# A change to a kernel

A Trainium2 kernel in raw Bass. Each change is traced through the code before it is run; then its result is given, and at the end why.

## The inputs

From the reference program:

~~~python
D_MODEL = 1024
BATCH = 1
SEQ = 1024
DEPTH = 2
GRID_W = 64
CTX_LEN = 256
HEAD_DIM = 64
CONV_W = 256
CONV_GROUPS = 4
CONV_K = 3
RET_HEADS = 6
RET_W = RET_HEADS * HEAD_DIM
NA_HEADS = 6
NA_W = NA_HEADS * HEAD_DIM
MIX_W = CONV_W + RET_W + NA_W
RET_CHUNK = 128
WIN_H = 8
WIN_W = 16
ROPE_BASE = 10000.0
LN_EPS = 1e-5
DEEPNORM_ALPHA = (2 * DEPTH) ** 0.25
DEEPNORM_BETA = (8 * DEPTH) ** -0.25
PROJ_SPLITS = (RET_W, RET_W, NA_W, NA_W,
               RET_W, RET_W, NA_W, NA_W,
               CONV_W, CONV_W, CONV_W, CONV_W)
PROJ_W = sum(PROJ_SPLITS)
KV_W = 2 * RET_W + 2 * NA_W
F32 = jnp.float32
DEPTH_2 = 1
POOL_WINDOWS = (2, 4, 8, 16)
POOL_GROUPS = len(POOL_WINDOWS)
POOL_WIDTH = D_MODEL // 2
POOL_GROUP_DIM = POOL_WIDTH // POOL_GROUPS
RNN_WIDTH = D_MODEL
RNN_HEADS = 16
RNN_HEAD_DIM = RNN_WIDTH // RNN_HEADS
RNN_CONV = 4
LRU_C = 8.0
D_FF = 3 * D_MODEL
FFN_CONV = 3
PLE_DIM = 256
N_BRANCH = 2
RMS_EPS = 1e-6
IN_POOL = POOL_WIDTH
IN_RNN_X = RNN_WIDTH
def setup_inputs(seed=0):
    out = dict(first_inputs(seed))
    for name, value in second_inputs(seed + 1).items():
        if name != "x":
            out[name + "_2"] = value
    return out
def setup_inputs(seed=0):
    import zlib
    import numpy as np
    out = dict(_drawn_inputs(seed))
    spreads = {}
    factors = {'ctx': 3.256,
     'b_mod': 8.0,
     'conv_b': 51.425,
     'na_rpb': 64.0,
     'ln_g': 3.363,
     'b_rg_gates_2': 46.684,
     'ffn_conv_b_2': 5.164,
     'g_ple_gate_2': 22.815,
     'g_ple_post_2': 11.574,
     'ln_b': 7.24,
     'g_mix_pre_2': 3.297,
     'g_mix_post_2': 3.754,
     'pool_scale_2': 4.236,
     'conv_b_2': 2.668,
     'g_ffn_pre_2': 2.691,
     'g_ffn_post_2': 3.88}
    for name, (base, spread) in spreads.items():
        noise = np.random.default_rng([zlib.crc32(name.encode()), seed]).standard_normal(out[name].shape)
        drawn = base * np.exp(spread * noise) if base else spread * noise
        out[name] = __import__('jax').numpy.asarray(drawn.astype(out[name].dtype))
    for name, factor in factors.items():
        out[name] = (out[name] * factor).astype(out[name].dtype)
    return out
~~~

## The kernel

This version passes the check below. Parts that the changes do not touch are left out, as marked.

~~~python
from contextlib import ExitStack
import numpy as np
import concourse.bass as bass
from concourse import mybir
F32 = mybir.dt.float32
F32R = mybir.dt.float32r
ALU = mybir.AluOpType
ACT = mybir.ActivationFunctionType
AX = mybir.AxisListType
P = 128
D = 1024
KD = D // P
SEQ = 1024
CTX = 256
T1 = CTX + SEQ
NT = T1 // P
NC = CTX // P
HD = 64
PAIRS = 3
# ... lines 20 to 28 stand in the diff
MASKED = -1e30
FF_GROUPS, FF_CHUNKS = 3, 8
L_SLABS = 40
G_RET, G_NA, G_CONV, G_OUT = 0, 12, 24, 32
G_RNN = 2 * L_SLABS
G_RMIX = G_RNN + 16
G_POOL = G_RMIX + 16
G_PMIX = G_POOL + 4
# ... lines 37 to 52 left out
VEC = {}
# ... lines 54 to 66 left out
    TEMPS[_name] = _at
    _at += 8
OUT_TILES = [[(0, 2), (2, 4), (6, 4)], [(2, 2), (4, 3), (7, 3)]]
BACK = [1, 0] + list(range(NT - 1, NC, -1))
# ... lines 71 to 76 stand in the diff
    def count(self):
        return self.n if self.j is None else self.j * self.per + (self.n + self.m)
    def step(self, ins):
        ins.then_inc(self.sem, 1)
        if self.j is None:
            self.n += 1
        else:
            self.m += 1
    def link(self, ins):
        self.step(ins)
        self.eng.wait_ge(self.sem, self.count())
    def enter(self, j, per):
        self.j, self.per, self.m = j, per, 0
    def leave(self, turns):
        assert self.m == self.per, (self.m, self.per)
        self.n += turns * self.per
        self.j = None
def build_kernel(nc, xT, cT, modw, vecs, mats, ropes, rets, bias, s8, s4, s2, rgw, poolw, pooltab, pT, outT):
    V, A, T, G = nc.vector, nc.scalar, nc.tensor, nc.gpsimd
    with ExitStack() as ctx:
        arena = ctx.enter_context(nc.sbuf_tensor("arena", [P, 53208], F32))
        base = 229344 - 53208 * 4
        def at(name, word, shape, dt=F32):
            size = int(np.prod(shape[1:]))
            assert word + size <= 53208, name
            return nc.alloc_sbuf_tensor_at(name, shape, dt, offset=base + 4 * word)
        W_A, W_B, W_C = 0, 2 * KD * T1, 3 * KD * T1
# ... lines 104 to 108 left out
        Y = at("Y", W_B, [P, KD, T1])
        QK = at("QK", W_C, [P, 6, T1])
        Vt = at("Vt", W_C + 6 * T1, [P, NT, 3 * P])
        W_CT = W_C + 6 * T1 + NT * 3 * P
# ... lines 113 to 121 left out
        dtmp = at("dtmp", W_CT + 2304, [P, 6, P])
        qw = [at("qw0", W_CT + 2304, [P, 2, 4 * P]), at("qw1", W_B + 1024, [P, 2, 4 * P])]
        kw = at("kw", W_B, [P, 2, NT, P])
        W_YNA = W_B + 5 * T1
        VT = at("VT", W_YNA, [P, 3, T1])
# ... lines 127 to 137 stand in the diff
        xin = at("xin", W_C, [P, KD, T1])
        stage = at("stage", W_C + 8 * T1, [P, 3, T1])
        y_sum = stage[:, 2, :]
# ... lines 141 to 173 left out
        st = at("st", w + 232, [P, 2, 8])
# ... lines 175 to 177 left out
        ident, ones, blk = cm[:, 0, :], cm[:, 1, :], cm[:, 2, :]
        def vcol(name, i, n=1):
            o, size = VEC[name]
            assert i + n <= size
            return vec[:, o + i:o + i + n]
        ps = ctx.enter_context(nc.psum_tensor("ps", [P, 8 * 512], F32))
        BANK = 512
        x_saved = nc.dram_tensor("x_saved", [KD, P, T1], F32).ap()
        sems = {}
        def sem(name):
            sems[name] = ctx.enter_context(nc.semaphore(name))
            return sems[name]
        raw_loaded = [sem("raw_loaded0"), sem("raw_loaded1")]
        zero_set = sem("zero_set")
        hi_done, split_done = sem("hi_done"), sem("split_done")
        slab_done, evac_done = sem("slab_done"), sem("evac_done")
        const_in, x_in, mod_in = sem("const_in"), [sem(f"x_in{i}") for i in range(4)], [sem(f"mod_in{i}") for i in range(8)]
        modring_in = [sem("modring_in0"), sem("modring_in1")]
        cact_ready, mod_used = sem("cact_ready"), sem("mod_used")
        sp_tmp, sp_hi, sp_lo = sem("sp_tmp"), sem("sp_hi"), sem("sp_lo")
        dve_step, act_step = sem("dve_step"), sem("act_step")
        tab_in, rot_ready, rope_done = sem("tab_in"), sem("rot_ready"), sem("rope_done")
        vt_ready, vt_used = sem("vt_ready"), sem("vt_used")
        kt_ready, kt_used = sem("kt_ready"), sem("kt_used")
        lg_ready, dtab, wtab = sem("lg_ready"), sem("dtab"), sem("wtab")
        u_ready, state_ready = sem("u_ready"), sem("state_ready")
        qw_ready = sem("qw_ready")
        sc_ready, sd_ready, o_ready, o_used = sem("sc_ready"), sem("sd_ready"), sem("o_ready"), sem("o_used")
# ... lines 206 to 216 stand in the diff
                                                               sem("std_ready"))
        diff_ready, xn_ready = sem("diff_ready"), sem("xn_ready")
        sq_added, y_added = sem("sq_added"), sem("y_added")
        rnn_xc, rnn_gates, rnn_act, rnn_m2, rnn_mult = (sem("rnn_xc"), sem("rnn_gates"), sem("rnn_act"),
                                                                  sem("rnn_m2"), sem("rnn_mult"))
        mix_used, pool_d, pool_ps = sem("mix_used"), sem("pool_d"), sem("pool_ps")
        ff_conv, ff_gelu, acc_used, out_ready, out_done = (sem("ff_conv"), sem("ff_gelu"),
# ... lines 224 to 234 stand in the diff
                sp.dma_start(raw[s][:, :k * P], array[bass.ds(place, 1)].rearrange("a p n -> p (a n)"))\
                    .then_inc(raw_loaded[s], 16)
            for i in range(0, 8, 2):
                sp.dma_start(modfirst[:, 2 * i:2 * i + 2, :], modw[2 * i:2 * i + 2].rearrange("a p n -> p a n"))\
                    .then_inc(mod_in[i], 16)
            load(0, 0, s8, 0, KD)
            load(1, 1, s8, 1, KD)
# ... lines 242 to 248 stand in the diff
                        sp.wait_ge(split_done, j * 2 + (g0 + s - 1))
                        load(None, s, array, j * step + place, k)
            for n in range(KD):
                sp.wait_ge(out_ready, n + 1)
                sp.dma_start(outT[n], B2[:, n, :]).then_inc(out_done, 16)
            sp.wait_ge(out_done, 16 * KD)
        @block.gpsimd
        def _(pool):
# ... lines 257 to 259 left out
            def split(s, k, g):
                n = k * P
                G.tensor_tensor(w_hi[s][:, :n], raw[s][:, :n], zero.to_broadcast([P, n]), ALU.add).then_inc(hi_done, 1)
# ... lines 263 to 265 left out
            def weighted_queries(l):
                pool.wait_ge(wtab, l + 1)
                for p in range(PAIRS):
                    q = o_groups(l, p)
                    for i, (n0, cnt) in enumerate(OUT_TILES[l]):
                        if i == 1:
                            pool.wait_ge(u_ready, 2 * (3 * l + p) + 2)
                        elif q + i:
                            pool.wait_ge(o_ready, q + (1 if i else 0))
                        qs = QK[:, 3 + p, n0 * P:(n0 + cnt) * P].rearrange("p (t f) -> p t f", f=P)
                        for d in range(2):
# ... lines 277 to 283 stand in the diff
                        split(s, KD, s)
                lo = 1 if g0 == 0 else 0
                with pool.Fori(lo, pairs) as j:
                    for s, k in ((0, k0), (1, k1)):
                        g = j * 2 + (g0 + s)
                        pool.wait_ge(raw_loaded[s], j * 16 + (8 * g0 + 16))
                        pool.wait_ge(slab_done, g - 1)
# ... lines 291 to 293 left out
        FULL = [(0, 0, 512), (512, 512, 512), (1024, 1024, 256)]
        XONLY = [(CTX, 0, 512), (CTX + 512, 512, 512)]
        XPART = [(CTX, CTX, 512 - CTX), (512, 512, 512), (1024, 1024, 256)]
# ... lines 297 to 301 left out
        def _(pe):
            def slab(g, s, hi, lo, k_n, segs, slot, ready=None, first=False, between=None):
# ... lines 304 to 307 left out
                for k in range(k_n):
                    if ready is not None:
                        pe.wait_ge(sp_lo, ready + k + 1)
                    kk = slice(k * P, (k + 1) * P)
                    for wt, xx, n in ((w_hi, hi, 0), (w_hi, lo, 1), (w_lo, hi, 2)):
                        for t0, c0, size in segs:
                            last = T.matmul(ps[:, o + c0:o + c0 + size], wt[s][:, kk], xx[:, k, t0:t0 + size],
# ... lines 315 to 339 left out
            for l in range(2):
# ... lines 341 to 425 left out
                for p in range(PAIRS):
# ... lines 427 to 430 left out
                    for d in range(2):
                        for x, n in enumerate(BACK if d else range(NT - 1)):
                            b = 3 * d * BANK + x * P
                            last = T.matmul(ps[:, b:b + P], kw[:, d, n, :], Vt[:, n, p * P:(p + 1) * P],
# ... lines 435 to 462 left out
                slab(g0 + G_NA + 6, 0, h_hi, h_lo, KD, part, 3)
                pe.wait_ge(evac_done, g0 + G_NA + 6)
                transpose_values(18 * l + 9)
                slab(g0 + G_NA + 7, 1, h_hi, h_lo, KD, part, 3)
                with pe.Fori(1, 3) as j:
# ... lines 468 to 538 stand in the diff
                            if k == 1:
                                pe.wait_ge(evac_done, j * 2 + (g0 + G_CONV + s))
                            if k in (1, 3, 5):
# ... lines 542 to 547 left out
                pe.wait_ge(evac_done, g0 + L_SLABS)
                pe.wait_ge(y_added, l + 1)
                for t0, c0, size in segs:
                    last = T.matmul(ps[:, c0:c0 + size], ones, y_sum[:, t0:t0 + size], start=True, stop=True)
                last.then_inc(stat_ready, 1)
                for k in range(KD):
                    pe.wait_ge(stat_sq, 8 * l + k + 1)
                    for t0, c0, size in segs:
                        last = T.matmul(ps[:, 3 * BANK + c0:3 * BANK + c0 + size], ones, stage[:, k % 2, t0:t0 + size],
# ... lines 557 to 559 left out
            def sumsq(base_k):
                for k in range(KD):
                    sq = T2[:, k % 2, :] if base_k == 16 else C2[:, 8 + k, :]
                    pe.wait_ge(stat_sq, {16: 16, 25: 32, 34: 48}[base_k] + k + 1)
                    for t0, c0, size in SEC:
                        last = T.matmul(ps[:, 4 * BANK + c0:4 * BANK + c0 + size], ones, sq[:, t0:t0 + size],
                                        start=(k == 0), stop=(k == KD - 1))
                    last.then_inc(stat_used, 1)
            def sumsq_added(m, total):
                pe.wait_ge(sq_added, m)
                for t0, c0, size in SEC:
                    last = T.matmul(ps[:, 4 * BANK + c0:4 * BANK + c0 + size], ones, total[:, t0:t0 + size],
# ... lines 572 to 622 left out
        def _(act):
# ... lines 624 to 648 left out
            for l in range(2):
# ... lines 650 to 657 left out
                def evac_part(g, dst, func=ACT.Copy, scale=1.0):
                    evac(g, dst[:, skip:], T1 - skip, 3, func, scale, skip)
# ... lines 660 to 695 left out
                A.activation(gch[:], lgl[:, 12:18], ACT.Exp, scale=float(P)).then_inc(wtab, 1)
                evac_values(18 * l)
                for p in range(PAIRS):
                    for i, (n0, cnt) in enumerate(OUT_TILES[l]):
                        act.wait_ge(o_ready, o_groups(l, p) + i + 1)
                        b = (i % 2) * BANK
# ... lines 702 to 712 stand in the diff
                        if HN_AT[l][u] == 8:
                            taken(0, QK)
                        act.wait_ge(hn_diff, c + 1)
                        A.activation(hn_tmp[:, 0, c0:c0 + size],
                                     QK[:, bass.ds(j + 3, 1), c0:c0 + size].rearrange("p a n -> p (a n)"), ACT.Square)\
                            .then_inc(hn_sq, 1)
                        if HN_AT[l][u] == 6:
                            taken(0, QK)
                        act.wait_ge(hn_var, c + 1)
# ... lines 722 to 800 stand in the diff
                            act.wait_ge(mod_used, MOD_FIRST + 8 + m - 5)
                        act.dma_start(modring6[:, m % 6, :], modw[MOD_FIRST + 8 + m]).then_inc(mod_in[m % 6], 16)
                for m in range(6):
# ... lines 804 to 813 left out
                cs = xcols(l)
# ... lines 815 to 836 left out
                if l == 0:
                    for k in range(KD):
                        act.wait_ge(sp_tmp, TEMPS["h1"] + k + 1)
                        A.activation(h_hi[:, k, :], xin[:, k, :], ACT.Copy).then_inc(sp_hi, 1)
                        own.link(A.activation(Y[:, k, :], Y[:, k, :], ACT.Identity, scale=vcol("lng0", k),
                                              bias=vcol("lnb0", k)))
# ... lines 843 to 968 left out
        def _(dve):
# ... lines 970 to 1021 left out
            for l in range(2):
# ... lines 1023 to 1041 left out
                V.tensor_scalar(wk[:, 0:6], lgl[:, 0:6], vcol("cols", 0), None, ALU.mult)
                V.tensor_scalar(wk[:, 6:12], lgl[:, 6:12], vcol("cols", 1), None, ALU.mult).then_inc(dtab, 1)
# ... lines 1044 to 1048 left out
                for p in range(PAIRS):
# ... lines 1050 to 1063 left out
                    def decayed(i):
# ... lines 1065 to 1068 left out
                        for a in range(2):
                            b = (6 + a) * BANK
                            last = V.tensor_tensor(SD[i % 2][:, a, :cnt * P].rearrange("p (t f) -> p t f", f=P),
# ... lines 1072 to 1075 left out
                    for d in range(2):
                        dve.wait_ge(u_ready, 2 * (3 * l + p) + d + 1)
                        for x in range(NT - 1):
                            for a in range(2):
# ... lines 1080 to 1083 left out
                                else:
                                    ins = V.scalar_tensor_tensor(ST[r, d, x, r], ST[r, d, x - 1, r],
# ... lines 1086 to 1096 left out
                with dve.Fori(0, PAIRS) as j:
                    own.enter(j, 2 * nu)
                    for u, (c0, size) in enumerate(HN_SEGS[l]):
                        c = j * nu + (9 * l + u)
                        o = QK[:, bass.ds(j + 3, 1), c0:c0 + size].rearrange("p a n -> p (a n)")
                        y = Y[:, bass.ds(j + 2, 1), c0:c0 + size].rearrange("p a n -> p (a n)")
                        dve.wait_ge(hn_mean, c + 1)
                        V.tensor_tensor(o, o, ps[:, 6 * BANK:6 * BANK + size], ALU.subtract).then_inc(hn_diff, 1)
                        dve.wait_ge(hn_std, c + 1)
                        own.link(V.reciprocal(hn_tmp[:, 1, c0:c0 + size], hn_tmp[:, 1, c0:c0 + size]))
# ... lines 1107 to 1170 stand in the diff
                    dve.wait_ge(evac_done, ge + 2)
                    if c == 0:
                        if l == 0:
# ... lines 1174 to 1202 left out
                for n in range(KD):
# ... lines 1204 to 1206 left out
                    if n:
                        dve.wait_ge(xn_ready, 8 * l + n + 1)
                        ins = V.tensor_tensor(y_sum[:, cs], Y[:, 0, cs] if n == 1 else y_sum[:, cs], Y[:, n, cs], ALU.add)
# ... lines 1210 to 1372 left out
def constants():
    f = np.float32
    ident = np.eye(P, dtype=f)
# ... lines 1376 to 1392 left out
    row, col = (t // GRID_W).astype(f), (t % GRID_W).astype(f)
# ... lines 1394 to 1396 left out
    for g in range(4):
        tab[g] = 1.0 / np.minimum(np.arange(16) + 1, 2 << g)
    pooltab = np.tile(tab.reshape(1, 64), (P, 1))
    cols = np.stack([P - 1 - i, i], 1).astype(f)
    eps = np.tile(np.array([[LN_EPS, RMS_EPS]], f), (P, 1))
# ... lines 1402 to 1423 stand in the diff
    a = {k: np.asarray(v) for k, v in inputs.items()}
    mats, rets, ropes, pooltab, cols, eps = constants()
    xall = np.concatenate([a["ctx"][0], a["x"][0]], 0)
    xT = xall.T.reshape(KD, P, T1)
# ... lines 1428 to 1453 left out
    parts = []
# ... lines 1455 to 1470 left out
    s8 = np.concatenate(parts)
# ... lines 1472 to 1484 left out
    for name, v in arrays.items():
        v = np.ascontiguousarray(v)
        ins[name] = v
        args.append(nc.dram_tensor(name, v.shape, F32, kind="ExternalInput").ap())
    args.append(nc.dram_tensor("outT", (KD, P, SEQ), F32, kind="ExternalOutput").ap())
# ... lines 1490 to 1493 left out
~~~

## The check

Each version is built for the chip and then run in the instruction-level simulator with its race detector on. The run must end, and the outputs must be finite and agree with the reference within bounds. A version can fail by a data race, a semaphore race, a deadlock, NaN or inf, wrong values, a read of memory that it has not written, or a refusal by the build. The simulator fills memory that was never written with NaN and refuses most reads of bytes that still belong to an earlier tile.

## Change 1, to the kernel above

~~~diff
--- before.py
+++ after.py
@@ -20,9 +20,9 @@
 GRID_W, WIN_H, WIN_W = 64, 8, 16
 ROWS = SEQ // GRID_W
 QT = SEQ // P
-KEYT = 5
-LOC = KEYT * P
+LOC = 3 * P
 KEYS = LOC + CTX
+BLK_W = P // ROWS
 ALPHA = 4.0 ** 0.25
 LN_EPS, RMS_EPS = 1e-5, 1e-6
 LRU_C = 8.0
@@ -71,6 +71,21 @@
 STATE_AT = [lambda n: n - 1, lambda n: 0 if n == 0 else NT - n]
 def o_groups(layer, pair):
     return 3 * (3 * layer + pair)
+def key_blocks(t, a):
+    if t >= QT:
+        return [(x, LOC + x * P if a == 0 else x * P) for x in range(NC)]
+    tiles = [NC + b for b in range(max(t - 1, 0), min(t + 2, QT))]
+    if a == 0:
+        return ([(n, LOC - (len(tiles) - x) * P) for x, n in enumerate(tiles)]
+                + [(x, LOC + x * P) for x in range(NC)])
+    return [(x, x * P) for x in range(NC)] + [(n, CTX + x * P) for x, n in enumerate(tiles)]
+def key_span(t, a):
+    cols = [c for _, c in key_blocks(t, a)]
+    return min(cols), max(cols) + P
+def turned_blocks(t):
+    return [(a, n, c) for a in range(2) for n, c in key_blocks(t, a)]
+def turned_groups(t):
+    return -(-len(turned_blocks(t)) // 4)
 class Chain:
     def __init__(self, eng, sem):
         self.eng, self.sem, self.n, self.j, self.per, self.m = eng, sem, 0, None, 0, 0
@@ -127,11 +142,10 @@
         ST = at("ST", W_YNA, [P, 2, NT, P])
         SD = [at("SD0", W_YNA + 2 * T1, [P, 2, 4 * P]), at("SD1", W_B, [P, 2, 4 * P])]
         hn_tmp = at("hn_tmp", W_B, [P, 2, T1])
-        biasb = at("biasb", W_CT, [P, 2, 2, LOC])
-        Sb = [at("Sb0", W_CT + 4 * LOC, [P, KEYS]), at("Sb1", W_B + KEYS, [P, KEYS])]
-        PT = at("PT", W_B, [P, KEYS])
-        QZ = at("QZ", W_B + 2 * KEYS, [P, 2, 2, P])
-        OS = at("OS", W_B + 2 * KEYS + 512, [P, 2, P])
+        B_SLOT = 2 * LOC + CTX
+        biasb = at("biasb", W_CT, [P, 2, B_SLOT])
+        PT = at("PT", W_CT + 2 * B_SLOT, [P, 2 * KEYS])
+        Sb = at("Sb", W_B, [P, 2, 2, KEYS])
         ev = at("ev", W_C, [P, 4, T1])
         convu = at("convu", W_C + 4 * T1, [P, T1 + 4])
         convo = at("convo", W_C + 5 * T1 + 8, [P, T1 + 2])
@@ -206,11 +220,10 @@
         hn_mean, hn_diff, hn_sq, hn_var, hn_std, hn_done = (sem("hn_mean"), sem("hn_diff"), sem("hn_sq"),
                                                             sem("hn_var"), sem("hn_std"), sem("hn_done"))
         bias_in = [sem("bias_in0"), sem("bias_in1")]
-        qz_ready, s_ready, nm_ready = sem("qz_ready"), sem("s_ready"), sem("nm_ready")
+        s_ready, nm_ready = sem("s_ready"), sem("nm_ready")
         p_ready, pt_ready, pt_dve, pt_act = sem("p_ready"), sem("pt_ready"), sem("pt_dve"), sem("pt_act")
-        rinv_ready, pv_ready, os_ready, ot_ready, ot_used = (sem("rinv_ready"), sem("pv_ready"), sem("os_ready"),
-                                                             sem("ot_ready"), sem("ot_used"))
-        qz_clear = sem("qz_clear")
+        rinv_ready, pv_ready, y_used = sem("rinv_ready"), sem("pv_ready"), sem("y_used")
+        ctx_clear = sem("ctx_clear")
         conv_done = sem("conv_done")
         xr_in, xs_out = sem("xr_in"), sem("xs_out")
         stat_sq, stat_used, stat_ready, std_ready = (sem("stat_sq"), sem("stat_used"), sem("stat_ready"),
@@ -224,11 +237,30 @@
                                                                     sem("acc_used"), sem("out_ready"), sem("out_done"))
         block = ctx.enter_context(nc.Block())
         CUTS = (0, 14, L_SLABS + 14, G_PMIX)
-        RUNS = [(g, (CUTS[i + 1] - g) // 2, (s8, g, 2), (s8, g + 1, 2), KD, KD) for i, g in enumerate(CUTS[:3])] + [
+        BIAS_CUTS = (0, G_CONV + 4, L_SLABS + G_CONV + 4, G_PMIX)
+        def runs(cuts):
+            return [(g, (cuts[i + 1] - g) // 2, (s8, g, 2), (s8, g + 1, 2), KD, KD) for i, g in enumerate(cuts[:3])] + [
                 (G_PMIX, 8, (s8, S8_GP, 1), (s4, 0, 1), KD, 4),
                 (G_WO, 40, (s8, S8_WO, 2), (s8, S8_WO + 1, 2), KD, KD),
                 (G_PLEP, 4, (s2, 0, 2), (s2, 1, 2), 2, 2),
                 (G_PLEG, 4, (s8, S8_PLEG, 2), (s8, S8_PLEG + 1, 2), KD, KD)]
+        def na_tiles(l):
+            return QT + (NC if l == 0 else 0)
+        def na_unit(l, j, t):
+            return (0 if l == 0 else PAIRS * na_tiles(0)) + j * na_tiles(l) + t
+        def groups_before(l, j, t):
+            whole = [sum(turned_groups(x) for x in range(na_tiles(m))) for m in range(2)]
+            return (0 if l == 0 else PAIRS * whole[0]) + j * whole[l] + sum(turned_groups(x) for x in range(t))
+        def act_groups_before(l, j, t):
+            whole = [sum((turned_groups(x) + 1) // 2 for x in range(na_tiles(m))) for m in range(2)]
+            return (0 if l == 0 else PAIRS * whole[0]) + j * whole[l] + sum((turned_groups(x) + 1) // 2 for x in range(t))
+        def bias_number(l, j, t):
+            return (PAIRS * l + j) * QT + t
+        def load_bias(eng, l, j, t):
+            b = bias_number(l, j, t)
+            eng.dma_start(biasb[:, b % 2, :], bias[b]).then_inc(bias_in[b % 2], 16)
+        def by_blocks(x):
+            return x.rearrange("p (b r c) -> p r b c", r=ROWS, c=BLK_W)
         @block.sync
         def _(sp):
             def load(g, s, array, place, k):
@@ -242,7 +274,19 @@
             for i in range(0, 4, 2):
                 sp.dma_start(Y[:, 2 * i:2 * i + 2, :], xT[2 * i:2 * i + 2].rearrange("k p t -> p k t"))\
                     .then_inc(x_in[i], 16)
-            for g0, pairs, a0, a1, k0, k1 in RUNS:
+            def biases(l):
+                for j in range(PAIRS):
+                    for t in range(QT):
+                        if j == 0 and t < 2:
+                            continue
+                        before = na_unit(l, j, t - 2) if t >= 2 else na_unit(l, j, 0) - (2 - t if l else 1)
+                        if t == 0 and l == 0:
+                            before = na_unit(l, j - 1, QT - 2)
+                        sp.wait_ge(nm_ready, 2 * before + 2)
+                        load_bias(sp, l, j, t)
+            for g0, pairs, a0, a1, k0, k1 in runs(BIAS_CUTS):
+                if g0 in BIAS_CUTS[1:3]:
+                    biases(BIAS_CUTS.index(g0) - 1)
                 lo = 1 if g0 == 0 else 0
                 with sp.Fori(lo, pairs) as j:
                     for s, (array, place, step), k in ((0, a0, k0), (1, a1, k1)):
@@ -277,7 +321,7 @@
                             last = G.tensor_tensor(qw[i % 2][:, d, :cnt * P].rearrange("p (t f) -> p t f", f=P), qs,
                                                    WQ[:, d, p, :].unsqueeze(1).to_broadcast([P, cnt, P]), ALU.mult)
                         last.then_inc(qw_ready, 1)
-            for g0, pairs, a0, a1, k0, k1 in RUNS:
+            for g0, pairs, a0, a1, k0, k1 in runs(CUTS):
                 if g0 == 0:
                     for s in range(2):
                         pool.wait_ge(raw_loaded[s], 16)
@@ -468,71 +512,75 @@
                     for s in range(2):
                         slab(j * 2 + (g0 + G_NA + 6 + s), s, h_hi, h_lo, KD, part, 3)
                 pe.wait_ge(evac_done, g0 + G_NA + 12)
-                tiles = QT + (NC if l == 0 else 0)
-                per = 2 * tiles
-                ub = 0 if l == 0 else 3 * 2 * (QT + NC)
-                with pe.Fori(0, PAIRS) as j:
-                    def scores(i):
-                        u = j * per + (ub + i)
-                        s, (t, a) = i % 2, divmod(i, 2)
-                        pe.wait_ge(qz_ready, u + 1)
-                        if i >= 2:
-                            pe.wait_ge(p_ready, u - 1)
-                        rows = QZ[:, t % 2, a, :]
-                        o = 2 * s * BANK
-                        if t < QT:
-                            k0 = CTX + min(max(t - 2, 0), QT - KEYT) * P
-                            T.matmul(ps[:, o:o + 512], rows, QK[:, bass.ds(j, 1), k0:k0 + 512], start=True, stop=True)
-                            T.matmul(ps[:, o + 512:o + LOC], rows, QK[:, bass.ds(j, 1), k0 + 512:k0 + LOC],
-                                     start=True, stop=True)
-                        T.matmul(ps[:, o + LOC:o + KEYS], rows, QK[:, bass.ds(j, 1), 0:CTX], start=True, stop=True)\
-                            .then_inc(s_ready, 1)
-                    def turn_keys(i):
-                        u = j * per + (ub + i)
-                        s, (t, a) = i % 2, divmod(i, 2)
-                        first = 0 if t < QT else KEYT
-                        pe.wait_ge(p_ready, u + 1)
-                        lu = j * (2 * QT) + (6 * QT * l + min(i, 2 * QT))
-                        if i:
-                            pe.wait_ge(pt_dve, lu)
-                            pe.wait_ge(pt_act, u)
-                        for x in range(first, KEYT + NC):
-                            last = T.transpose(ps[:, 4 * BANK + x * P:4 * BANK + (x + 1) * P], Sb[s][:, x * P:(x + 1) * P],
-                                               ident)
-                        last.then_inc(pt_ready, 1)
-                    def apply(i):
-                        u = j * per + (ub + i)
-                        t, a = divmod(i, 2)
-                        first = 0 if t < QT else KEYT
-                        if t < QT:
-                            pe.wait_ge(pt_dve, j * (2 * QT) + (6 * QT * l + i + 1))
-                        pe.wait_ge(pt_act, u + 1)
-                        if i:
-                            pe.wait_ge(os_ready, u)
-                        k0 = NC + min(max(t - 2, 0), QT - KEYT)
-                        for x in range(first, KEYT + NC):
-                            n = k0 + x if x < KEYT else x - KEYT
-                            last = T.matmul(ps[:, 6 * BANK:6 * BANK + HD], PT[:, x * P:(x + 1) * P],
-                                            Vt[:, n, bass.ds(j * P + HD * a, HD)], start=(x == first),
-                                            stop=(x == KEYT + NC - 1))
-                        last.then_inc(pv_ready, 1)
-                    def turn(t):
-                        n = j * tiles + (ub // 2 + t)
-                        pe.wait_ge(os_ready, j * per + (ub + 2 * t + 2))
-                        if t:
-                            pe.wait_ge(ot_used, n)
-                        T.transpose(ps[:, 7 * BANK:7 * BANK + P], OS[:, t % 2, :], ident).then_inc(ot_ready, 1)
-                    scores(0)
-                    scores(1)
-                    for i in range(per):
-                        turn_keys(i)
-                        if i + 2 < per:
-                            scores(i + 2)
-                        if i >= 3 and i % 2:
-                            turn(i // 2 - 1)
-                        apply(i)
-                    turn(tiles - 1)
-                pe.wait_ge(ot_used, ub // 2 + PAIRS * tiles)
+                units = [(j, t) for j in range(PAIRS) for t in range(na_tiles(l))]
+                ub = na_unit(l, 0, 0)
+                def scores(i):
+                    j, t = units[i]
+                    if i:
+                        pe.wait_ge(nm_ready, 2 * (ub + i))
+                    q0 = CTX + t * P if t < QT else (t - QT) * P
+                    parts = []
+                    for a in range(2):
+                        o, mine = 2 * a * BANK, []
+                        for n, c in key_blocks(t, a):
+                            if mine and mine[-1][0] + mine[-1][2] == n * P and c % 512 and (c < 512) == (mine[-1][1] < 512):
+                                mine[-1][2] += P
+                            else:
+                                mine.append([n * P, c, P])
+                        parts.append([(a, o + c, k0, size) for k0, c, size in mine])
+                    for x in range(max(len(m) for m in parts)):
+                        for mine in parts:
+                            if x < len(mine):
+                                a, c, k0, size = mine[x]
+                                r = slice(HD * a, HD * (a + 1))
+                                last = T.matmul(ps[:, c:c + size], QK[r, 3 + j, q0:q0 + P], QK[r, j, k0:k0 + size],
+                                                start=True, stop=True)
+                    last.then_inc(s_ready, 1)
+                def turn_keys(i):
+                    j, t = units[i]
+                    blocks = turned_blocks(t)
+                    ga, gt = act_groups_before(l, j, t), groups_before(l, j, t)
+                    for x, (a, _, c) in enumerate(blocks):
+                        if c == key_span(t, a)[0]:
+                            pe.wait_ge(p_ready, 2 * (ub + i) + a + 1)
+                        if x == 0 and ga:
+                            pe.wait_ge(pt_act, ga)
+                        if x == 4 and gt - ga:
+                            pe.wait_ge(pt_dve, gt - ga)
+                        o = 4 * BANK + x * P
+                        last = T.transpose(ps[:, o:o + P], Sb[:, i % 2, a, c:c + P], ident)
+                        if x % 4 == 3 or x == len(blocks) - 1:
+                            last.then_inc(pt_ready, 1)
+                def apply(i):
+                    j, t = units[i]
+                    ga, gt = act_groups_before(l, j, t + 1), groups_before(l, j, t + 1)
+                    pe.wait_ge(pt_act, ga)
+                    pe.wait_ge(pt_dve, gt - ga)
+                    if ub + i:
+                        pe.wait_ge(y_used, ub + i)
+                    o = 7 * BANK
+                    blocks = turned_blocks(t)
+                    half = len(blocks) // 2
+                    for x in range(half):
+                        for a in range(2):
+                            n, c = blocks[a * half + x][1], (a * half + x) * P
+                            T.matmul(ps[HD * a:HD * (a + 1), o:o + P], Vt[:, n, j * P + HD * a:j * P + HD * (a + 1)],
+                                     PT[:, c:c + P], start=(x == 0), stop=(x == half - 1), skip_group_check=True)
+                    pe.wait_ge(rinv_ready, ub + i + 1)
+                    for a in range(2):
+                        last = T.matmul(ps[HD * a:HD * (a + 1), o + P:o + 2 * P],
+                                        st[:, i % 2, 6 + a:7 + a].to_broadcast([P, HD]), ident, start=True, stop=True,
+                                        skip_group_check=True)
+                    last.then_inc(pv_ready, 1)
+                scores(0)
+                for i in range(len(units)):
+                    if i + 1 < len(units):
+                        scores(i + 1)
+                    turn_keys(i)
+                    if i:
+                        apply(i - 1)
+                apply(len(units) - 1)
+                pe.wait_ge(y_used, ub + len(units))
                 with pe.Fori(0, 4) as j:
                     for s in range(2):
                         def three(k):
@@ -702,11 +750,13 @@
                         A.activation(QK[:, 3 + p, n0 * P:(n0 + cnt) * P], ps[:, b:b + cnt * P], ACT.Copy).then_inc(o_used, 1)
                 ga = g0 + G_NA
                 nu = len(HN_SEGS[l])
-                with act.Fori(0, PAIRS) as j:
+                for j in range(PAIRS):
                     def taken(s, dst):
                         act.wait_ge(slab_done, j * 2 + (ga + s + 1))
                         o = s * 3 * BANK
-                        A.activation(dst[:, bass.ds(j, 1), :].rearrange("p a n -> p (a n)"), ps[:, o:o + T1], ACT.Copy)\
+                        A.activation(dst[:, j, :CTX], ps[:, o:o + CTX], ACT.Copy)
+                        A.activation(by_blocks(dst[:, j, CTX:]),
+                                     ps[:, o + CTX:o + T1].rearrange("p (r b c) -> p r b c", r=ROWS, c=BLK_W), ACT.Copy)\
                             .then_inc(evac_done, 1)
                     for u, (c0, size) in enumerate(HN_SEGS[l]):
                         c = j * nu + (9 * l + u)
@@ -722,79 +772,46 @@
                         A.activation(hn_tmp[:, 1, c0:c0 + size], ps[:, 7 * BANK:7 * BANK + size], ACT.Sqrt,
                                      bias=vcol("eps", 0)).then_inc(hn_std, 1)
                     taken(1, VT)
-                def load_bias(j, t):
-                    act.dma_start(biasb[:, t % 2, :, :],
-                                  bias[bass.ds(j * QT + (PAIRS * QT * l + t), 1)].rearrange("u p a n -> p (u a) n"))\
-                        .then_inc(bias_in[t % 2], 16)
                 act.wait_ge(hn_done, (9, 15)[l])
-                load_bias(0, 0)
-                load_bias(0, 1)
+                load_bias(act, l, 0, 0)
+                load_bias(act, l, 0, 1)
                 for c in range(3):
-                    evac_part(ga + 6 + 2 * c, QK[:, 3 + c, :], scale=HD ** -0.5)
+                    act.wait_ge(slab_done, ga + 6 + 2 * c + 1)
+                    if l == 0:
+                        A.activation(QK[:, 3 + c, :CTX], ps[:, 0:CTX], ACT.Copy, scale=HD ** -0.5)
+                    A.activation(by_blocks(QK[:, 3 + c, CTX:]),
+                                 ps[:, CTX:T1].rearrange("p (r b c) -> p r b c", r=ROWS, c=BLK_W), ACT.Copy,
+                                 scale=HD ** -0.5).then_inc(evac_done, 1)
                     if c == 0:
                         evac_values(18 * l + 9)
                     evac_part(ga + 7 + 2 * c, Y[:, 5 + c, :], ACT.Silu)
-                tiles = QT + (NC if l == 0 else 0)
-                per = 2 * tiles
-                ub = 0 if l == 0 else 3 * 2 * (QT + NC)
-                act.wait_ge(qz_clear, l + 1)
-                def query(j, i):
-                    u = j * per + (ub + i)
-                    t, a = divmod(i, 2)
-                    c0 = CTX + t * P if t < QT else (t - QT) * P
-                    if not isinstance(j, int) or PAIRS * per * l + j * per + i >= 4:
-                        act.wait_ge(s_ready, u - 3)
-                    r = slice(HD * a, HD * (a + 1))
-                    A.activation(QZ[r, t % 2, a, :], QK[r, bass.ds(j + 3, 1), c0:c0 + P], ACT.Copy)\
-                        .then_inc(qz_ready, 1)
-                def pair(j, more):
-                    def exps(i):
-                        u = j * per + (ub + i)
-                        s, t = i % 2, i // 2
-                        act.wait_ge(nm_ready, u + 1)
-                        o = 2 * s * BANK
-                        if t < QT:
-                            A.activation(Sb[s][:, :LOC], Sb[s][:, :LOC], ACT.Exp, bias=st[:, s, 2:3],
-                                         accum_out=st[:, s, 3:4])
-                        A.activation(Sb[s][:, LOC:], ps[:, o + LOC:o + KEYS], ACT.Exp, bias=st[:, s, 2:3],
-                                     accum_out=st[:, s, 4:5]).then_inc(p_ready, 1)
-                    def rest(i):
-                        u = j * per + (ub + i)
-                        c0 = 512 if i < 2 * QT else LOC
-                        act.wait_ge(pt_ready, u + 1)
-                        A.activation(PT[:, c0:KEYS], ps[:, 4 * BANK + c0:4 * BANK + KEYS], ACT.Copy).then_inc(pt_act, 1)
-                    def output(i):
-                        u = j * per + (ub + i)
-                        s, (t, a) = i % 2, divmod(i, 2)
-                        act.wait_ge(rinv_ready, u + 1)
-                        act.wait_ge(pv_ready, u + 1)
-                        if t >= 2:
-                            act.wait_ge(ot_ready, j * tiles + (ub // 2 + t - 1))
-                        A.activation(OS[:, t % 2, HD * a:HD * (a + 1)], ps[:, 6 * BANK:6 * BANK + HD], ACT.Copy,
-                                     scale=st[:, s, 6:7]).then_inc(os_ready, 1)
-                    exps(0)
-                    act.wait_ge(nm_ready, j * per + (ub + 2))
-                    load_bias(j, 2)
-                    for i in range(per):
-                        rest(i)
-                        if i + 4 < per:
-                            query(j, i + 4)
-                        elif more:
-                            query(j + 1, i + 4 - per)
-                        if i + 1 < per:
-                            exps(i + 1)
-                        output(i)
-                        if i % 2 and i // 2 + 3 < QT:
-                            act.wait_ge(nm_ready, j * per + (ub + i + 3))
-                            load_bias(j, i // 2 + 3)
-                        if more and i == 2 * QT - 2:
-                            load_bias(j + 1, 0)
-                            load_bias(j + 1, 1)
-                for i in range(4):
-                    query(0, i)
-                with act.Fori(0, PAIRS - 1) as j:
-                    pair(j, True)
-                pair(PAIRS - 1, False)
+                units = [(j, t) for j in range(PAIRS) for t in range(na_tiles(l))]
+                ub = na_unit(l, 0, 0)
+                def exps(i, a):
+                    j, t = units[i]
+                    c0, c1 = key_span(t, a)
+                    act.wait_ge(nm_ready, 2 * (ub + i) + a + 1)
+                    p = Sb[:, i % 2, a, c0:c1]
+                    A.activation(p, p, ACT.Exp, bias=st[:, i % 2, 2 + a:3 + a], accum_out=st[:, i % 2, 4 + a:5 + a])\
+                        .then_inc(p_ready, 1)
+                def turned(i):
+                    j, t = units[i]
+                    n = len(turned_blocks(t))
+                    for g in range(0, turned_groups(t), 2):
+                        c0, c1 = 4 * g * P, min(4 * g + 4, n) * P
+                        act.wait_ge(pt_ready, groups_before(l, j, t) + g + 1)
+                        if g == 0 and ub + i:
+                            act.wait_ge(pv_ready, ub + i)
+                        A.activation(PT[:, c0:c1], ps[:, 4 * BANK + c0:4 * BANK + c1], ACT.Copy).then_inc(pt_act, 1)
+                exps(0, 0)
+                exps(0, 1)
+                for i in range(len(units)):
+                    if i + 1 < len(units):
+                        exps(i + 1, 0)
+                    turned(i)
+                    if i + 1 < len(units):
+                        exps(i + 1, 1)
+                act.wait_ge(y_used, ub + len(units))
                 def load_second(m):
                     if l == 0 and m < 24:
                         if m >= 6:
@@ -1107,64 +1124,58 @@
                         own.link(V.tensor_tensor(o, o, hn_tmp[:, 1, c0:c0 + size], ALU.mult))
                         V.tensor_tensor(y, y, o, ALU.mult).then_inc(hn_done, 1)
                 own.leave(PAIRS)
-                V.memset(QZ[:], 0.0).then_inc(qz_clear, 1)
-                tiles = QT + (NC if l == 0 else 0)
-                per = 2 * tiles
-                ub = 0 if l == 0 else 3 * 2 * (QT + NC)
-                locals_ = 2 * QT
-                steps_per = locals_ * 3 + (per - locals_)
-                with dve.Fori(0, PAIRS) as j:
-                    own.enter(j, steps_per)
-                    def maxima(i):
-                        u = j * per + (ub + i)
-                        s, (t, a) = i % 2, divmod(i, 2)
-                        o = 2 * s * BANK
-                        dve.wait_ge(s_ready, u + 1)
-                        if i >= 2:
-                            dve.wait_ge(p_ready, u - 1)
-                        if t < QT:
-                            dve.wait_ge(bias_in[t % 2], j * (16 * QT // 2) + (16 * (3 * QT // 2 * l + t // 2 + 1)))
-                        if i >= 2:
-                            dve.wait_ge(pt_ready, u - 1)
-                        if t < QT:
-                            own.step(V.reduce_max(st[:, s, 0:1], ps[:, o + LOC:o + KEYS], AX.X))
-                            own.link(V.tensor_tensor_reduce(out=Sb[s][:, :LOC], in0=ps[:, o:o + LOC],
-                                                            in1=biasb[:, t % 2, a, :], scale=1.0, scalar=MASKED,
-                                                            op0=ALU.add, op1=ALU.max, accum_out=st[:, s, 1:2]))
-                            V.tensor_scalar(st[:, s, 2:3], st[:, s, 0:1], st[:, s, 1:2], -1.0, ALU.max, ALU.mult)\
-                                .then_inc(nm_ready, 1)
-                        else:
-                            own.link(V.reduce_max(st[:, s, 0:1], ps[:, o + LOC:o + KEYS], AX.X))
-                            V.tensor_scalar(st[:, s, 2:3], st[:, s, 0:1], -1.0, None, ALU.mult).then_inc(nm_ready, 1)
-                    def sums(i):
-                        u = j * per + (ub + i)
-                        s, t = i % 2, i // 2
-                        dve.wait_ge(p_ready, u + 1)
-                        if i >= 2:
-                            dve.wait_ge(os_ready, u - 1)
-                        if t < QT:
-                            own.link(V.tensor_tensor(st[:, s, 5:6], st[:, s, 3:4], st[:, s, 4:5], ALU.add))
-                            V.reciprocal(st[:, s, 6:7], st[:, s, 5:6]).then_inc(rinv_ready, 1)
-                            dve.wait_ge(pt_ready, u + 1)
-                            V.tensor_copy(PT[:, 0:512], ps[:, 4 * BANK:5 * BANK]).then_inc(pt_dve, 1)
-                        else:
-                            V.reciprocal(st[:, s, 6:7], st[:, s, 4:5]).then_inc(rinv_ready, 1)
-                    def place(t):
-                        c0 = CTX + t * P if t < QT else (t - QT) * P
-                        dve.wait_ge(ot_ready, j * tiles + (ub // 2 + t + 1))
-                        y = Y[:, bass.ds(j + 5, 1), c0:c0 + P].rearrange("p a n -> p (a n)")
-                        V.tensor_tensor(y, ps[:, 7 * BANK:7 * BANK + P], y, ALU.mult).then_inc(ot_used, 1)
-                    maxima(0)
-                    maxima(1)
-                    for i in range(per):
-                        sums(i)
-                        if i >= 4 and i % 2 == 0:
-                            place(i // 2 - 2)
-                        if i + 2 < per:
-                            maxima(i + 2)
-                    place(tiles - 2)
-                    place(tiles - 1)
-                own.leave(PAIRS)
+                units = [(j, t) for j in range(PAIRS) for t in range(na_tiles(l))]
+                ub = na_unit(l, 0, 0)
+                def maxima(i):
+                    j, t = units[i]
+                    dve.wait_ge(s_ready, ub + i + 1)
+                    b = bias_number(l, j, min(t, QT - 1))
+                    dve.wait_ge(bias_in[b % 2], 16 * (b // 2 + 1))
+                    if i >= 2:
+                        dve.wait_ge(pt_ready, groups_before(l, *units[i - 1]))
+                    m = st[:, i % 2, :]
+                    for a in range(2):
+                        c0, c1 = key_span(t, a)
+                        o = 2 * a * BANK
+                        own.link(V.tensor_tensor_reduce(out=Sb[:, i % 2, a, c0:c1], in0=ps[:, o + c0:o + c1],
+                                                        in1=biasb[:, b % 2, a * LOC + c0:a * LOC + c1], scale=1.0,
+                                                        scalar=MASKED, op0=ALU.add, op1=ALU.max, accum_out=m[:, a:a + 1]))
+                        V.tensor_scalar(m[:, 2 + a:3 + a], m[:, a:a + 1], -1.0, None, ALU.mult).then_inc(nm_ready, 1)
+                def sums(i):
+                    dve.wait_ge(p_ready, 2 * (ub + i) + 2)
+                    if i >= 2:
+                        dve.wait_ge(pv_ready, ub + i - 1)
+                    V.reciprocal(st[:, i % 2, 6:8], st[:, i % 2, 4:6]).then_inc(rinv_ready, 1)
+                def turned(i):
+                    j, t = units[i]
+                    n = len(turned_blocks(t))
+                    if n > 4:
+                        c0, c1 = 4 * P, min(8, n) * P
+                        dve.wait_ge(pt_ready, groups_before(l, j, t) + 2)
+                        if ub + i:
+                            dve.wait_ge(pv_ready, ub + i)
+                        V.tensor_copy(PT[:, c0:c1], ps[:, 4 * BANK + c0:4 * BANK + c1]).then_inc(pt_dve, 1)
+                def place(i):
+                    j, t = units[i]
+                    dve.wait_ge(pv_ready, ub + i + 1)
+                    o = 7 * BANK
+                    if t < QT:
+                        y = Y[:, 5 + j, CTX:].rearrange("p (r b c) -> p r b c", r=ROWS, c=BLK_W)[:, :, t, :]
+                        outs = [ps[:, o + x * P:o + (x + 1) * P].rearrange("p (r c) -> p r c", c=BLK_W) for x in range(2)]
+                    else:
+                        y = Y[:, 5 + j, (t - QT) * P:(t - QT + 1) * P]
+                        outs = [ps[:, o + x * P:o + (x + 1) * P] for x in range(2)]
+                    own.link(V.tensor_tensor(y, outs[0], y, ALU.mult))
+                    V.tensor_tensor(y, outs[1], y, ALU.mult).then_inc(y_used, 1)
+                maxima(0)
+                for i in range(len(units)):
+                    if i + 1 < len(units):
+                        maxima(i + 1)
+                    sums(i)
+                    turned(i)
+                    if i:
+                        place(i - 1)
+                place(len(units) - 1)
                 cs = xcols(l)
                 for c in range(2):
                     ge = g0 + G_CONV + 4 * c
@@ -1402,22 +1413,25 @@
     return mats, rets, ropes, pooltab, cols, eps
 def bias_layout(rpb):
     L, H = rpb.shape[:2]
-    q = np.arange(P)
-    kk = np.arange(LOC)
-    out = np.empty((L, PAIRS, QT, P, 2, LOC), np.float32)
+    i = np.arange(P)
+    out = np.zeros((L, PAIRS, QT, P, 2 * LOC + CTX), np.float32)
     for t in range(QT):
-        k0 = min(max(t - 2, 0), QT - KEYT)
-        r, c = 2 * t + q // GRID_W, q % GRID_W
-        kr, kc = 2 * k0 + kk // GRID_W, kk % GRID_W
+        r, c = i // BLK_W, BLK_W * t + i % BLK_W
         rs = np.clip(r - WIN_H // 2, 0, ROWS - WIN_H)
         cs = np.clip(c - WIN_W // 2, 0, GRID_W - WIN_W)
-        ok = ((kr[None] >= rs[:, None]) & (kr[None] < rs[:, None] + WIN_H)
-              & (kc[None] >= cs[:, None]) & (kc[None] < cs[:, None] + WIN_W))
-        dr = np.where(ok, kr[None] - r[:, None] + WIN_H - 1, 0)
-        dc = np.where(ok, kc[None] - c[:, None] + WIN_W - 1, 0)
-        part = np.where(ok[None, None], rpb[:, :, dr, dc], np.float32(MASKED))
-        out[:, :, t] = part.reshape(L, PAIRS, 2, P, LOC).transpose(0, 1, 3, 2, 4)
-    return out.reshape(L * PAIRS * QT, P, 2, LOC)
+        for a in range(2):
+            for n, col in key_blocks(t, a):
+                if n < NC:
+                    continue
+                kr, kc = i // BLK_W, BLK_W * (n - NC) + i % BLK_W
+                ok = ((kr[None] >= rs[:, None]) & (kr[None] < rs[:, None] + WIN_H)
+                      & (kc[None] >= cs[:, None]) & (kc[None] < cs[:, None] + WIN_W))
+                dr = np.where(ok, kr[None] - r[:, None] + WIN_H - 1, 0)
+                dc = np.where(ok, kc[None] - c[:, None] + WIN_W - 1, 0)
+                part = np.where(ok[None, None], rpb[:, a::2][:, :, dr, dc], np.float32(MASKED))
+                at = a * LOC + col
+                out[:, :, t, :, at:at + P] = part
+    return out.reshape(L * PAIRS * QT, P, 2 * LOC + CTX)
 def kernel(**inputs):
     import concourse.bacc as _bacc
     from concourse.bass_utils import run_bass_kernel_spmd as _run
~~~

### Trace

1. Hunks in order.
 - Constants: `LOC = 3 * P` = 384, KEYS = 640, `BLK_W` = 8.
 - Helpers `key_blocks`, `key_span`, `turned_blocks`, `turned_groups`.
 - SBUF: `biasb`, `PT` at W_CT; `Sb` at W_B; QZ and OS go.
 - Semaphores: qz/os/ot names go, `y_used` is new, `ctx_clear` is idle.
 - Queues: `runs(BIAS_CUTS)` on sync with `biases(l)`; gpsimd keeps CUTS.
 - PE: `scores`, `turn_keys`, `apply` unrolled; banks 0-3, 4-6, 7.
 - ACT: block-ordered evacuations, `exps`, `turned`.
 - DVE: `maxima`, `sums`, `turned`, `place`.
 - Host: `bias_layout`.

2. Geometry. A block is 16 rows by 8 columns = 128 tokens, eight blocks. Query columns 8t..8t+7 have window starts 8t-8..8t-1 and ends up to 8t+14, so blocks t-1..t+1. At t=0 the start clips to 0, end 15: blocks 0,1. At t=7 starts clip to 48: blocks 6,7. `key_blocks` lists exactly these.

3. Block order. K and V go through `taken`, with the source `(r b c)` and destination `(b r c)` both viewed as `p r b c`; Q likewise. VT is thus turned into Vt by block tile. Y stays in token order, and `place` indexes `[:, :, t, :]` of `(r b c)` against `(r c)` outputs, [P,16,8] each. Consistent. The increment now follows the second of two activations; the Trainium skill's PSUM page gives ScalarE a strict FIFO with updates at completion, so it covers the first.

4. Does the Q evacuation read the right PSUM? It reads `ps[:, CTX:T1]`; the slab is called with s=0, and `taken` reads s=0 at offset 0. The `slab` offset line is left out, but XPART places token 256 at column 256, agreeing with this. In layer 1 the context part is skipped, and there are no context units.

5. Space. B_SLOT = 768+256 = 1024. biasb is W_CT..+2048, PT 2048..3328. The former biasb plus Sb0 reached 2560+896 = 3456, so the total shrinks. Sb is 2*2*640 = 2560 words at W_B, exactly 2*T1: Y[:,0:2] only, as hn_tmp. hn_tmp's last readers precede Sb's first write on DVE or are chained through hn_std. PT over qw0 is reached only after the retention work of the same layer.

6. Bias layout. A slot holds a=0 locals at 0..384, zeros at 384..640, a=1 locals at 640..1024. For a=1, `a * LOC + c0` puts context at 384 and locals at 640. Edge t=0, a=0 spans 128..640; a=1 spans 0..512. Context units span 384..640 for a=0 and 0..256 for a=1, both reading zeros. `rpb[:, a::2]` is head 2*pair+a, as the old reshape had it.

7. Bias reuse. Slot is b%2. Layer 0, next pair t=0: waits on unit t=6 of the previous pair, slot 0's last reader; t=1 waits on the last context unit, which still reads t=7's slot. Layer 1 uses units -2 and -1. `nm_ready` follows `own.link` after the TTR, so the read is over. Counts: b=2 needs bias_in0 >= 32, and its DMA is issued after nm_ready 2, hence after b=0 was awaited. Can two DMAs share the semaphore in flight? No, by that same wait. ACT's b=24 follows hn_done of layer 1.

8. Can sync block weights behind biases? Run 0 has 14 pairs, loading to slab 27. Load 27 needs split_done 26, i.e. slab 25 split, which needs slab_done 24: slabs 0..23, all before attention. Slab 28 would need work after attention anyway. Layer 1: 64..67 before cut 68, same arithmetic. BIAS_CUTS[3] = 116, 24 pairs from 68. `(s8, g, 2)` keeps places. Gpsimd's raw_loaded counts depend only on slab number. No block.

9. Scores. t=3, a=0: columns 0..384, then context 384..512, then 512..640, each inside a bank; a=1: 0..256, 256..512, 512..640. Row halves 0-63 write banks 0,1 and 64-127 banks 2,3, so two row tiles never share a bank, which the Trainium skill's PSUM page names as a collision. Unit i+1 waits nm_ready 2*(ub+i+1), so both reads of unit i are over. Unit 0 waits evac_done G_NA+12, after ACT's earlier evacuations.

10. Turning. Interior units have 10 blocks, groups 4,4,2 in banks 4,5,6; edges 8 blocks; context 4. ACT copies groups 0 and 2, DVE group 1. act_groups: 2,1,1; DVE: 1,1,0. `turn_keys` waits pt_act for all earlier units before bank 4 (and thereby 6), and pt_dve before block 4. p_ready is awaited at the first block of each a: column 0 or 128 (384 for context) for a=0, column 0 for a=1. PT is rewritten only after pv_ready ub+i on both engines.

11. Apply. Lhs Vt [128,64], rhs PT block, out dims by queries at partitions 64a. The two interleaved groups sit in bank 7 but in different quadrants; the PSUM page calls these independent. The rinv matmul with `start=True` clears bits, not data, after both groups have stopped. `st` broadcast [P,64] times ident yields rinv[q] on each row. `half` blocks per a match PT's order. The next apply waits y_used ub+i. Each `place` multiply has one PSUM input, and the pair is joined by `own.link`.

12. st columns. 0,1 max; 2,3 negated; 4,5 sums; 6,7 reciprocal; width 8. `exps(i)` rewriting 4,5 follows nm_ready of maxima(i), issued on DVE after sums(i-2); `sums(i)` rewriting 6,7 waits pv_ready ub+i-1. Sb slot reuse waits `groups_before(units[i-1])`, all groups through unit i-2.

13. Cycle? For i=3: PE scores(4) needs maxima(3), DVE trip 2. turn_keys(3) needs exps(3,1), ACT trip 2, behind turned(2), which needs apply(1), PE trip 2. apply(2) needs turned(2) on both, place(1) (DVE trip 2) and sums(2) (DVE trip 2). DVE trip 3: maxima(4) needs scores(4) and turn_keys(2); turned(3) needs turn_keys(3) and apply(2); place(2) needs apply(2). Nothing waits on a later trip. First trip: zero counts are skipped by `if i`, `if ga`, `if ub + i`. Last: apply and place of the last unit, y_used 30 after layer 0 (3*10), 54 after layer 1.

14. Exit. PE waits all y_used before conv slabs. DVE's conv buffers over QK and Vt follow its own last place, hence pv_ready, hence all PE reads. ACT waits y_used before `load_second`. Any left-out use of removed names cannot be judged.

15. Forecast. No fault found. The riskiest new access is bank 7, with interleaved column halves and DVE reading between; it closes by `pe.wait_ge(y_used, ub + i)` and the per-quadrant rule. Residual doubt lies in the stride-0 stationary operand, on which the Trainium skill does not say, and in unseen lines. The version is expected to pass.

Verdict before the run: it passes the check (chance of passing: 80 in 100).

### Result

The version passed the check.

## Why change 1 passed

A near version failed with a data race:

~~~text
PsumBankConflict: PSUM bank conflict (core 0): Activation READ(ps) and the earlier PE WRITE(ps) both use PSUM bank 5, partitions 0-31, and nothing orders them: the earlier instruction is PE instruction #2284 and engine Activation is only synchronized with PE instructions through #2281.
Prior Instruction I-2359 :  PE Matmult out=[dt.float32@ps_set+2944:[[4096, 128], [1, 128]]] in=[dt.float32@cm_106_set:[[384, 128], [1, 128]], dt.float32@Sb_74_set+896:[[2560, 128], [1, 128]]] start_tensor_calc=True stop_tensor_calc=True is_transpose=True tile_size=(128, 128) tile_position=(0, 0) 
[cut]
~~~

From that version to this one (the hunks that bear on the fault; 2 others are left out):

~~~diff
--- before.py
+++ after.py
@@ -83,4 +83,8 @@
     cols = [c for _, c in key_blocks(t, a)]
     return min(cols), max(cols) + P
+def turned_blocks(t):
+    return [(a, n, c) for a in range(2) for n, c in key_blocks(t, a)]
+def turned_groups(t):
+    return -(-len(turned_blocks(t)) // 4)
 class Chain:
     def __init__(self, eng, sem):
@@ -245,4 +249,10 @@
         def na_unit(l, j, t):
             return (0 if l == 0 else PAIRS * na_tiles(0)) + j * na_tiles(l) + t
+        def groups_before(l, j, t):
+            whole = [sum(turned_groups(x) for x in range(na_tiles(m))) for m in range(2)]
+            return (0 if l == 0 else PAIRS * whole[0]) + j * whole[l] + sum(turned_groups(x) for x in range(t))
+        def act_groups_before(l, j, t):
+            whole = [sum((turned_groups(x) + 1) // 2 for x in range(na_tiles(m))) for m in range(2)]
+            return (0 if l == 0 else PAIRS * whole[0]) + j * whole[l] + sum((turned_groups(x) + 1) // 2 for x in range(t))
         def bias_number(l, j, t):
             return (PAIRS * l + j) * QT + t
@@ -529,26 +539,32 @@
                 def turn_keys(i):
                     j, t = units[i]
-                    for a in range(2):
-                        pe.wait_ge(p_ready, 2 * (ub + i) + a + 1)
-                        if ub + i:
-                            pe.wait_ge((pt_act, pt_dve)[a], ub + i)
-                        for _, c in key_blocks(t, a):
-                            o = 4 * BANK + a * KEYS + c
-                            last = T.transpose(ps[:, o:o + P], Sb[:, i % 2, a, c:c + P], ident)
-                        last.then_inc(pt_ready, 1)
+                    blocks = turned_blocks(t)
+                    ga, gt = act_groups_before(l, j, t), groups_before(l, j, t)
+                    for x, (a, _, c) in enumerate(blocks):
+                        if c == key_span(t, a)[0]:
+                            pe.wait_ge(p_ready, 2 * (ub + i) + a + 1)
+                        if x == 0 and ga:
+                            pe.wait_ge(pt_act, ga)
+                        if x == 4 and gt - ga:
+                            pe.wait_ge(pt_dve, gt - ga)
+                        o = 4 * BANK + x * P
+                        last = T.transpose(ps[:, o:o + P], Sb[:, i % 2, a, c:c + P], ident)
+                        if x % 4 == 3 or x == len(blocks) - 1:
+                            last.then_inc(pt_ready, 1)
                 def apply(i):
                     j, t = units[i]
-                    pe.wait_ge(pt_act, ub + i + 1)
-                    pe.wait_ge(pt_dve, ub + i + 1)
-                    if ub + i >= 2:
-                        pe.wait_ge(y_used, ub + i - 1)
-                    o = 7 * BANK + 2 * P * (i % 2)
-                    blocks = [key_blocks(t, a) for a in range(2)]
-                    for x in range(len(blocks[0])):
+                    ga, gt = act_groups_before(l, j, t + 1), groups_before(l, j, t + 1)
+                    pe.wait_ge(pt_act, ga)
+                    pe.wait_ge(pt_dve, gt - ga)
+                    if ub + i:
+                        pe.wait_ge(y_used, ub + i)
+                    o = 7 * BANK
+                    blocks = turned_blocks(t)
+                    half = len(blocks) // 2
+                    for x in range(half):
                         for a in range(2):
-                            n, c = blocks[a][x]
+                            n, c = blocks[a * half + x][1], (a * half + x) * P
                             T.matmul(ps[HD * a:HD * (a + 1), o:o + P], Vt[:, n, j * P + HD * a:j * P + HD * (a + 1)],
-                                     PT[:, a, c:c + P], start=(x == 0), stop=(x == len(blocks[0]) - 1),
-                                     skip_group_check=True)
+                                     PT[:, c:c + P], start=(x == 0), stop=(x == half - 1), skip_group_check=True)
                     pe.wait_ge(rinv_ready, ub + i + 1)
                     for a in range(2):
@@ -780,9 +796,12 @@
                         .then_inc(p_ready, 1)
                 def turned(i):
-                    c0, c1 = key_span(units[i][1], 0)
-                    act.wait_ge(pt_ready, 2 * (ub + i) + 1)
-                    if ub + i:
-                        act.wait_ge(pv_ready, ub + i)
-                    A.activation(PT[:, 0, c0:c1], ps[:, 4 * BANK + c0:4 * BANK + c1], ACT.Copy).then_inc(pt_act, 1)
+                    j, t = units[i]
+                    n = len(turned_blocks(t))
+                    for g in range(0, turned_groups(t), 2):
+                        c0, c1 = 4 * g * P, min(4 * g + 4, n) * P
+                        act.wait_ge(pt_ready, groups_before(l, j, t) + g + 1)
+                        if g == 0 and ub + i:
+                            act.wait_ge(pv_ready, ub + i)
+                        A.activation(PT[:, c0:c1], ps[:, 4 * BANK + c0:4 * BANK + c1], ACT.Copy).then_inc(pt_act, 1)
                 exps(0, 0)
                 exps(0, 1)
@@ -1123,15 +1144,20 @@
                 def sums(i):
                     dve.wait_ge(p_ready, 2 * (ub + i) + 2)
+                    if i >= 2:
+                        dve.wait_ge(pv_ready, ub + i - 1)
                     V.reciprocal(st[:, i % 2, 6:8], st[:, i % 2, 4:6]).then_inc(rinv_ready, 1)
                 def turned(i):
-                    c0, c1 = key_span(units[i][1], 1)
-                    dve.wait_ge(pt_ready, 2 * (ub + i) + 2)
-                    if ub + i:
-                        dve.wait_ge(pv_ready, ub + i)
-                    V.tensor_copy(PT[:, 1, c0:c1], ps[:, 4 * BANK + KEYS + c0:4 * BANK + KEYS + c1]).then_inc(pt_dve, 1)
+                    j, t = units[i]
+                    n = len(turned_blocks(t))
+                    if n > 4:
+                        c0, c1 = 4 * P, min(8, n) * P
+                        dve.wait_ge(pt_ready, groups_before(l, j, t) + 2)
+                        if ub + i:
+                            dve.wait_ge(pv_ready, ub + i)
+                        V.tensor_copy(PT[:, c0:c1], ps[:, 4 * BANK + c0:4 * BANK + c1]).then_inc(pt_dve, 1)
                 def place(i):
                     j, t = units[i]
                     dve.wait_ge(pv_ready, ub + i + 1)
-                    o = 7 * BANK + 2 * P * (i % 2)
+                    o = 7 * BANK
                     if t < QT:
                         y = Y[:, 5 + j, CTX:].rearrange("p (r b c) -> p r b c", r=ROWS, c=BLK_W)[:, :, t, :]
~~~

The near version broke in the staging of transposed scores in banks 4 to 6. The rule, from the message and the Trainium skill's PSUM page: two engines must not touch one bank and quadrant unordered, even at different columns.

In the near version head a=0 filled staging columns 0..640 and a=1 640..1280, so both used bank 5. ACT waited `2 * (ub + i) + 1`, the signal after a=0, and read up to column 640. PE was already writing a=1 behind it. The message's write at `ps_set+2944` is 5*512 + 384, staging column 896; its source `Sb_74_set+896` is 640 + 256, so a=1, c=256. ACT was synchronized through #2281 and the write is #2284, the third a=1 transpose, which fits exactly.

Here `o = 4 * BANK + x * P` packs both heads' blocks, and `if x % 4 == 3 or x == len(blocks) - 1:` signals once per bank. ACT reads groups 0 and 2 (banks 4 and 6), DVE group 1 (bank 5). `pe.wait_ge(pt_act, ga)` and `pe.wait_ge(pt_dve, gt - ga)` hold back the next unit's overwrite.

Bank 7 likely had the same hazard: the near version let apply(i) start at `y_used` ub+i-1, with place(i-1) possibly still reading the other half. Now it waits `ub + i`. That pair is not named by the message; not run alone.

The trace in hindsight. The forecast was right. Step 10 decided it: groups 4,4,2 in banks 4,5,6, each with one reader, and reuse held by pt_act and pt_dve. Step 15 ranks bank 7 riskiest; the near run broke in bank 5, which step 10 had closed, though without saying that aligning groups to banks is what keeps PE's later writes of the same unit out of the bank being read; the waits on pt_act and pt_dve are still needed between units. Step 12's `sums` wait holds. Steps 4 and 14 rest partly on left-out lines. The pass settles, for the checker, the removed names and the stride-0 stationary operand; for the chip that operand stays unproved.

To carry over. When a change stages blocks from PE for other engines to copy, turn column spans into bank numbers, and check that each bank has one completion signal, one reader, and a wait for that reader before PE writes the bank again, or that any two engines that touch one bank and quadrant are ordered in some other way.
